# A change to a kernel

A Trainium2 kernel in Tile for eight cores. Each change is traced through the code before it is run; then its result is given, and at the end why.

## The inputs

From the reference program:

~~~python
D_MODEL = 2048
BATCH = 1
SEQ = 256
DEPTH = 2
N_EVEN = (DEPTH + 1) // 2
N_ODD = DEPTH // 2
D_FF = 256 * ((8 * D_MODEL + 3 * 256 - 1) // (3 * 256))
A_WIDTH = D_MODEL
A_CHUNK = 128
A_GROUP = 128
A_HEADS = A_WIDTH // A_GROUP
B_HEAD_DIM = 64
B_WIDTH = D_MODEL
B_HEADS = B_WIDTH // B_HEAD_DIM
B_GROUPS = 4
B_HPG = B_HEADS // B_GROUPS
B_STATE = 128
B_CONV = 4
B_CHUNK = 128
B_CONV_CH = B_WIDTH + 2 * B_GROUPS * B_STATE
AB_IN = 2 * A_WIDTH + B_WIDTH + B_CONV_CH + B_HEADS
AB_MIX = A_WIDTH + B_WIDTH
ATT_HEAD_DIM = 128
N_ATT_HEADS = D_MODEL // ATT_HEAD_DIM
D_HEADS = N_ATT_HEADS // 4
C_HEADS = N_ATT_HEADS - D_HEADS
C_WIDTH = C_HEADS * ATT_HEAD_DIM
D_WIDTH = D_HEADS * ATT_HEAD_DIM
CD_IN = 3 * (C_WIDTH + D_WIDTH)
CD_MIX = C_WIDTH + D_WIDTH
C_QBLOCK = 128
MOBA_BLOCK = 256
MOBA_TOPK = 3
MOBA_QSUB = 32
kernel_name = "hybrid_gmlp_ssd_stickbreak_moba_block"
~~~

The reference program's inputs, by name, type and shape, before any split over the cores:

~~~text
x: bfloat16 [1, 256, 2048]
c: bfloat16 [1, 2048]
norm_mix_g: bfloat16 [2, 2048]
norm_ffn_g: bfloat16 [2, 2048]
ada_w: bfloat16 [2, 2048, 12288]
ada_b: bfloat16 [2, 12288]
ffn_w_gate: bfloat16 [2, 2048, 5632]
ffn_w_up: bfloat16 [2, 2048, 5632]
ffn_w_down: bfloat16 [2, 5632, 2048]
ab_w_in: bfloat16 [1, 2048, 9248]
ab_w_out: bfloat16 [1, 4096, 2048]
gm_ln_g: bfloat16 [1, 2048]
gm_ln_b: bfloat16 [1, 2048]
gm_w_s: bfloat16 [1, 16, 128, 128]
gm_b_s: bfloat16 [1, 16, 128]
ssd_conv_w: bfloat16 [1, 4, 3072]
ssd_conv_b: bfloat16 [1, 3072]
ssd_dt_bias: bfloat16 [1, 32]
ssd_a_log: bfloat16 [1, 32]
ssd_d: bfloat16 [1, 32]
ssd_norm_g: bfloat16 [1, 2048]
cd_w_in: bfloat16 [1, 2048, 6144]
cd_w_out: bfloat16 [1, 2048, 2048]
moba_q_norm_g: bfloat16 [1, 128]
moba_k_norm_g: bfloat16 [1, 128]
~~~

## The kernel

This version passes the check below. Parts that the changes do not touch are left out, as marked.

~~~python
import numpy as np
import concourse.bass as bass
from concourse import mybir
BF = mybir.dt.bfloat16
F32 = mybir.dt.float32
ALU = mybir.AluOpType
AF = mybir.ActivationFunctionType
AX = mybir.AxisListType
G8 = [list(range(8))]
AXES = ("core_a", "core_b", "hbm")
D = 2048
EPS = 1e-6
NEG_BIG = -1e30
NAD = 6
SCALE = 128 ** -0.5
def input_shard_spec():
    return {
        "ffn_w_gate": (None, None, AXES),
        "ffn_w_up": (None, None, AXES),
        "ffn_w_down": (None, AXES, None),
        "cd_w_out": (None, AXES, None),
        "gm_w_s": (None, AXES, None, None),
# ... lines 23 to 33 left out
def kernel(tc, ins, outs):
    nc = tc.nc
    sp, act, dve, pe, pool_e = nc.sync, nc.scalar, nc.vector, nc.tensor, nc.gpsimd
    from contextlib import ExitStack
    es = ExitStack()
    with es:
# ... lines 40 to 44 left out
        def C(name, shape, dt=F32):
            return cst.tile(shape, dt, name=name)
        ALIAS = {"nsq": "sq", "xb": "vn", "fin": "vn2", "negt": "dg", "w_t": "vT", "wtt": "vsq",
# ... lines 48 to 50 left out
        ONE = {"xc", "cvt", "vT", "vsq", "guT", "szT", "xtok", "cbm", "xdt", "xw", "Ssb", "yo", "ytok", "yT", "yz", "ysq", "yzg",
               "yb", "vtk", "vn2", "ya2", "zt", "vn"}
        def W(name, shape, dt=F32):
            tag = ALIAS.get(name, name)
            return wk.tile(shape, dt, name=name, tag=tag, bufs=1 if tag in ONE else 2)
        def MM(name):
            return pmm.tile([128, 512], F32, name=name, tag="mm")
        def SM(name, shape=(128, 512), dt=F32):
            return psm.tile(list(shape), dt, name=name, tag="sm")
        pid = sp.partition_id()
        sp256 = sp.snap(pid * 256)
        sp128g = sp.snap((pid // 2) * 128)
        isd = pid // 6
# ... lines 64 to 69 left out
        def wdma(out, in_, cost=0.8):
            i = sp.dma_start(out=out, in_=in_)
            tot = 0.0
            for j in range(len(last) - 1, -1, -1):
                tot += last[j][1]
                if tot >= 2.9:
                    tc.add_manual_dep(i.ins, last[j][0].ins.name,
                                      mybir.DependencyInfo(mybir.DependencyClass.Sync, mybir.DependencyReason.DATA),
                                      reason="pace")
                    break
            last.append((i, cost))
            for _ in range(1):
                if small:
                    small.pop(0)()
            return i
        def wa(name):
            return wp.tile([128, 2048], BF, name=name, tag="wa", bufs=14)
        def wd(name):
            return wp.tile([128, 2048], BF, name=name, tag="wd", bufs=NAD)
        def kview(w2d):
            return w2d.rearrange("(k p) n -> p k n", p=128)
# ... lines 91 to 96 left out
        act.dma_start(out=V1[14:16, :], in_=ins["norm_ffn_g"][:, :])
        sp.dma_start(out=V1[0:12, :], in_=ins["ada_b"].rearrange("l (c d) -> (l c) d", c=6)[:, bass.ds(sp256, 256)])
        def later(out, in_):
            small.append(lambda: sp.dma_start(out=out, in_=in_))
        V2 = W("V2", [12, 256], BF)
        dve.memset(V2[:], 0.0)
        later(V2[0:1, :], ins["ssd_norm_g"][:, :])
        later(V2[1:5, :], ins["ssd_conv_w"][0][:, bass.ds(sp256, 256)])
        later(V2[11:12, 0:128], ins["moba_q_norm_g"][:, :])
        cbr = C("cbr", [1, 512], BF)
        later(cbr[:, 0:256], ins["ssd_conv_b"][:, bass.ds(sp256, 256)])
        for j in range(2):
            cs = slice(128 * j, 128 * j + 128)
# ... lines 110 to 124 left out
        for r in range(8):
            s_ = 1.0 if r >= 6 else 0.0
            tab[r] = [s_, 1 - s_, -(1 - s_) / 2, (1 - s_) / 2 + s_, s_ / 128, s_ * EPS + 1 - s_, 0, 0]
        seltab = nc.inline_tensor(tab, name="seltab")
        SEL = C("SEL", [128, 8])
        later(SEL[:], seltab[bass.ds(pid, 1), :].broadcast_to([128, 8]))
        ones_f = C("ones_f", [128, 128])
        dve.memset(ones_f[:], 1.0)
        id_f = C("id_f", [128, 128])
        pool_e.affine_select(out=id_f[:], in_=ones_f[:], pattern=[[-1, 128]], compare_op=ALU.is_equal,
                             fill=0.0, base=0, channel_multiplier=1)
        tri_f = C("tri_f", [128, 128])
        pool_e.affine_select(out=tri_f[:], in_=ones_f[:], pattern=[[1, 128]], compare_op=ALU.is_ge,
                             fill=0.0, base=0, channel_multiplier=-1)
        tri2 = C("tri2", [128, 128])
        pool_e.affine_select(out=tri2[:], in_=ones_f[:], pattern=[[-1, 128]], compare_op=ALU.is_ge,
                             fill=0.0, base=0, channel_multiplier=1)
        id_b = C("id_b", [128, 128], BF)
        tri_b = C("tri_b", [128, 128], BF)
        dve.tensor_copy(out=tri_b[:], in_=tri_f[:])
        dve.tensor_copy(out=id_b[:], in_=id_f[:])
        onec = C("onec", [128, 2], BF)
        dve.memset(onec[:], 1.0)
        one_row = C("one_row", [1, 128], BF)
        dve.memset(one_row[:], 1.0)
        mhalf = C("mhalf", [128, 4])
        dve.memset(mhalf[:], -0.5)
        L = {}
        def kview(w2d):
            return w2d.rearrange("(k p) n -> p k n", p=128)
        def load256(src, off, name, alloc):
            t = []
            for q in range(2):
                w = alloc(name)
                v = w[:].rearrange("p (k n) -> p k n", k=8)
                for e in range(2):
                    wdma(v[:, 4 * e:4 * e + 4, :], src[:, 8 * q + 4 * e:8 * q + 4 * e + 4, bass.ds(off, 256)])
                t.append(w)
            return t
        def ada_load(l, c):
            L["ada", l, c] = load256(kview(ins["ada_w"][l]), sp256 + c * 2048, "ada", wd)
        def gu_load(l):
            t = []
            gv = kview(ins["ffn_w_gate"][l])
            uv = kview(ins["ffn_w_up"][l])
            for q in range(8):
                w = wp.tile([128, 2, 1408], BF, name="wg", tag="wg", bufs=8)
                wdma(w[:, :, 0:704], gv[:, 2 * q:2 * q + 2, :], 1.1)
                wdma(w[:, :, 704:1408], uv[:, 2 * q:2 * q + 2, :], 1.1)
                t.append(w)
            L["gu", l] = t
        def down_load(l):
            t = []
            for i in range(6):
                w = wa("wdn")
                if i == 0:
                    wdma(w[64:128, :], ins["ffn_w_down"][l][0:64, :])
                else:
                    wdma(w[:], ins["ffn_w_down"][l][128 * i - 64:128 * i + 64, :], 1.6)
                t.append(w)
            L["down", l] = t
        ada_load(0, 1)
        ada_load(0, 0)
        abw = kview(ins["ab_w_in"][0])
        L["xs"] = load256(abw, sp256 + 6144, "abw", wa)
        t = []
        for q in range(2):
            w = wa("abw")
            v = w[:].rearrange("p (k s n) -> p k s n", k=8, s=2)
            for s_ in range(2):
                wdma(v[:, :, s_, :], abw[:, 8 * q:8 * q + 8, bass.ds(sp128g + 8192 + 512 * s_, 128)], 1.5)
            t.append(w)
        L["bc"] = t
        wdt = C("wdt", [128, 16, 4], BF)
        wdma(wdt[:], abw[:, :, bass.ds(sp4 + 9216, 4)])
        L["v"] = load256(abw, sp256 + 2048, "abw", wa)
        L["u"] = load256(abw, sp256, "abw", wa)
        L["z"] = load256(abw, sp256 + 4096, "abw", wa)
        L["about"] = []
        for kt in range(4):
            w = wa("abo")
            off = (2048 if kt >= 2 else 0) + 128 * (kt % 2)
            wdma(w[:], ins["ab_w_out"][0][bass.ds(sp256 + off, 128), :], 1.6)
            L["about"].append(w)
        while small:
            small.pop(0)()
        for c in (2, 4, 3):
            ada_load(0, c)
        gu_load(0)
        down_load(0)
        ada_load(0, 5)
        for c in (1, 0):
            ada_load(1, c)
        cdw = kview(ins["cd_w_in"][0])
        L["k"] = load256(cdw, cdk + 1536, "cdw", wa)
        L["q"] = load256(cdw, cdq, "cdw", wa)
        L["vv"] = load256(cdw, cdv + 3072, "cdw", wa)
        L["cdout"] = []
        for i in range(2):
            w = wa("cdo")
            wdma(w[:], ins["cd_w_out"][0][128 * i:128 * i + 128, :], 1.6)
            L["cdout"].append(w)
        for c in (2, 4, 3):
            ada_load(1, c)
        gu_load(1)
        down_load(1)
        ada_load(1, 5)
        ugf, ug, rd, lnx, ybx = [], [], [], [], []
        for h in range(2):
            ugf.append(C(f"ug{h}", [128, 8, 130]))
            ug.append(ugf[h][:].bitcast(BF))
            rd.append(C(f"rd{h}", [128, 8, 256], BF))
        lnx = [C("lnx", [128, 8, 4])]
        ybx = [C("ybx", [128, 8, 2])]
        cc = es.enter_context(tc.collective(replica_groups=G8, sems=22,
                                            shared_outs=[t_[:] for t_ in ugf + rd + lnx + ybx]))
        es.enter_context(tc.manual_schedule(engines={mybir.EngineType.PE, mybir.EngineType.Pool, mybir.EngineType.DVE,
                                                   mybir.EngineType.Activation}))
        sem_i = [0]
        def send(dst, src, **kw):
            s_ = cc.sems[sem_i[0]]
            sem_i[0] += 1
            inc = cc.remote_dma_broadcast_einops(dst, src, remote_sem=s_, **kw)
            cc.wait_inc(s_, inc, acquire=[dst])
        def take(gen, n):
            for _ in range(n):
                if next(gen, "end") == "end":
                    return
                yield
        def weave(dense, *sides):
            sides = list(sides)
            for _ in dense:
                for g in list(sides):
                    if next(g, "end") == "end":
                        sides.remove(g)
        def drain(*gens):
            gens = list(gens)
            while gens:
                for g in list(gens):
                    if next(g, "end") == "end":
                        gens.remove(g)
        def seq(*gens):
            for g in gens:
                yield from g
        pc = SM("pc", [128, 512], BF)
        pe.transpose(pc[:, 0:16], cT[:], id_b[0:16, 0:16])
        cact = C("cact", [128, 16], BF)
        cth = C("cth", [128, 16])
        chf = C("chf", [128, 16])
        act.preload_act_table_set("gelu_apprx_tanh_and_others")
        act.activation(out=cth[:], in_=pc[:, 0:16], func=AF.Tanh, scale=0.5)
        dve.tensor_scalar(out=chf[:], in0=pc[:, 0:16], scalar1=0.5, scalar2=None, op0=ALU.mult)
        dve.scalar_tensor_tensor(out=cact[:], in0=cth[:], scalar=1.0, in1=chf[:], op0=ALU.add, op1=ALU.mult)
        vec1 = C("vec1", [128, 2, 16])
        pv = SM("pv", [128, 512], BF)
        for j in range(2):
            pe.transpose(pv[:, 16 * j:16 * j + 16], V1[:, 128 * j:128 * j + 128], id_b[0:16, 0:16])
        dve.tensor_copy(out=vec1[:], in_=pv[:, 0:32].rearrange("p (j n) -> p j n", j=2))
        xo = C("xo", [128, 2, 256])
        for h in range(2):
            px = SM("px", [128, 512], BF)
            for j in range(2):
                pe.transpose(px[:, 128 * j:128 * j + 128], xt[:, h, 128 * j:128 * j + 128], id_b[:])
            dve.tensor_copy(out=xo[:, :, 128 * h:128 * h + 128],
                            in_=px[:, 0:256].rearrange("p (j t) -> p j t", j=2))
        mods = C("mods", [128, 2, 6, 2])
        gsc = C("gsc", [128, 2, 2, 2])
        gate1 = C("gate1", [128, 2, 2, 2])
        def ada_mm(l, c):
            t = L["ada", l, c]
            ps = SM("pada")
            for j in range(2):
                for k in range(16):
                    pe.matmul(ps[:, j:j + 1], t[k // 8][:, (k % 8) * 256 + 128 * j:(k % 8) * 256 + 128 * j + 128],
                              cact[:, k:k + 1], start=(k == 0), stop=(k == 15))
                yield
            dve.tensor_tensor(out=mods[:, l, c, :].unsqueeze(2), in0=ps[:, 0:2].unsqueeze(2),
                              in1=vec1[:, :, 6 * l + c:6 * l + c + 1], op=ALU.add)
            w = 1 if c >= 3 else 0
            if c % 3 == 1:
                row = 12 + 2 * w + l
                dve.scalar_tensor_tensor(out=gsc[:, l, w, :].unsqueeze(2), in0=mods[:, l, c, :].unsqueeze(2), scalar=1.0,
                                         in1=vec1[:, :, row:row + 1], op0=ALU.add, op1=ALU.mult)
            elif c % 3 == 2:
                dve.tensor_scalar(out=gate1[:, l, w, :], in0=mods[:, l, c, :], scalar1=1.0, scalar2=None, op0=ALU.add)
        def norm_send(l, w, h):
            ts = slice(128 * h, 128 * h + 128)
            payf = W("pay", [128, 130])
            pay = payf[:].bitcast(BF)
            sq = W("nsq", [128, 2, 128], BF)
            dve.tensor_scalar(out=pay[:, 0:128], in0=xo[:, 0, ts], scalar1=gsc[:, l, w, 0:1], scalar2=None, op0=ALU.mult)
            act.activation(out=sq[:], in_=xo[:, :, ts], func=AF.Square)
            act.mul(out=pay[:, 129:257], in_=xo[:, 1, ts], mul=gsc[:, l, w, 1:2])
            for j in range(2):
                dve.tensor_copy(out=pay[:, 129 * j + 128:129 * j + 129], in_=mods[:, l, 3 * w, j:j + 1])
            yield
            ps = SM("pns")
            for j in range(2):
                pe.matmul(ps[:, 0:1], sq[:, j, :], onec[:, 0:1], start=(j == 0), stop=(j == 1))
            dve.tensor_copy(out=payf[:, 129:130], in_=ps[:, 0:1])
            send(ugf[h][:], payf[:], repeat="R p f -> S p R f")
        drain(ada_mm(0, 1))
        drain(ada_mm(0, 0))
        for h in range(2):
            drain(norm_send(0, 0, h))
        vec2 = C("vec2", [128, 2, 12])
        cdiag = C("cdiag", [128, 4, 4, 128], BF)
        h4f = C("h4f", [128, 12])
        an = C("an", [128, 4])
        dskip = C("dskip", [128, 4, 128], BF)
        wT = C("wT", [128, 2, 128], BF)
        half_row = C("half_row", [1, 256], BF)
        dve.memset(half_row[:], 0.5)
        def mixer_consts():
            pv2 = SM("pv2", [128, 512], BF)
            for j in range(2):
                pe.transpose(pv2[:, 16 * j:16 * j + 12], V2[:, 128 * j:128 * j + 128], id_b[0:12, 0:12])
            dve.tensor_copy(out=vec2[:], in_=pv2[:, 0:32].rearrange("p (j n) -> p j n", j=2)[:, :, 0:12])
            for t in range(4):
                for k in range(4):
                    col = vec2[:, t, 1 + k:2 + k] if t < 2 else vec2[:, t - 2, 6 + k:7 + k]
                    dve.tensor_scalar(out=cdiag[:, t, k, :], in0=id_b[:], scalar1=col, scalar2=0.5, op0=ALU.mult,
                                      op1=ALU.mult)
        def mixer_consts2():
            for hd in range(4):
                dve.tensor_scalar(out=dskip[:, hd, :], in0=id_b[:], scalar1=h4f[:, 8 + hd:9 + hd], scalar2=None,
                                  op0=ALU.mult)
            pw = SM("pw", [128, 512], BF)
            for j in range(2):
                pe.transpose(pw[:, 128 * j:128 * j + 128], gws[:, j, :], id_b[:])
            for j in range(2):
                dve.tensor_tensor(out=wT[:, j, :], in0=pw[:, 128 * j:128 * j + 128], in1=tri_f[:], op=ALU.mult)
            yield
        NEGB = C("NEGB", [128, 128], BF)
        gqk = C("gqk", [128, 1])
        zcol = C("zcol", [128, 1])
        def attn_consts():
            t = W("negt", [128, 128])
            dve.scalar_tensor_tensor(out=t[:], in0=id_f[:], scalar=SEL[:, 1:2], in1=tri2[:],
                                     op0=ALU.mult, op1=ALU.subtract)
            dve.tensor_scalar(out=NEGB[:], in0=t[:], scalar1=1.0, scalar2=NEG_BIG, op0=ALU.add, op1=ALU.mult)
            dve.tensor_tensor(out=gqk[:], in0=vec2[:, 0, 11:12], in1=vec2[:, 1, 11:12], op=ALU.mult)
            dve.tensor_scalar(out=gqk[:], in0=gqk[:], scalar1=SEL[:, 0:1], scalar2=SEL[:, 1:2], op0=ALU.mult, op1=ALU.add)
            dve.memset(zcol[:], 0.0)
        def rsq_col(src_ap, n, scale, eps, name):
            t = W(name + "t", [128, n])
            dve.tensor_scalar(out=t[:], in0=src_ap, scalar1=scale, scalar2=eps, op0=ALU.mult, op1=ALU.add)
            r = W(name + "r", [128, n])
            pool_e.tensor_tensor(out=r[:], in0=t[:], in1=mhalf[:, 0:n], op=ALU.pow)
            return r
        def bc_diag(col):
            dg = W("dg", [128, 128])
            dve.tensor_scalar(out=dg[:], in0=id_f[:], scalar1=col, scalar2=None, op0=ALU.mult)
            return dg
        def bc_mm(dg):
            ps = SM("pbc")
            pe.matmul(ps[:, 0:128], ones_f[:], dg[:], start=True, stop=True)
            return ps
        def rs_begin(h):
            ss = W("nss", [128, 1])
            dve.tensor_reduce(out=ss[:], in_=ugf[h][:, :, 129:130].rearrange("p r o -> p (r o)"), axis=AX.X, op=ALU.add)
            r = rsq_col(ss[:], 1, 1.0 / D, EPS, "nr")
            return r, bc_diag(r[:])
        def rs_end(dg):
            ps = bc_mm(dg)
            bc = W("nbc", [128, 128])
            act.copy(out=bc[:], in_=ps[:, 0:128])
            return bc
        def mv(h, k, n=129):
            return ug[h][:, k // 2, 129 * (k % 2):129 * (k % 2) + n]
        def scaled(ps, n, bc):
            pv_ = ps[:, 0:129 * n].rearrange("p (n f) -> p n f", n=n)
            t = W("ev", [128, 3, 128])
            dve.tensor_tensor(out=t[:, 0:n, :], in0=pv_[:, :, 0:128], in1=bc[:].unsqueeze(1).broadcast_to([128, n, 128]),
                              op=ALU.mult)
            sh = W("evs", [128, 3])
            act.copy(out=sh[:, 0:n].unsqueeze(2), in_=pv_[:, :, 128:129])
            return t, sh
        def fin2(ps, bc, out, func=AF.Identity):
            t, sh = scaled(ps, 2, bc)
            for j in range(2):
                act.activation(out=out[:, j, :], in_=t[:, j, :], func=func, bias=sh[:, j:j + 1])
        def proj2(h, wt, name, out):
            ps = MM(name)
            for j in range(2):
                for k in range(16):
                    c0 = (k % 8) * 256 + 128 * j
                    pe.matmul(ps[:, 129 * j:129 * j + 129], wt[k // 8][:, c0:c0 + 128], mv(h, k),
                              start=(k == 0), stop=(k == 15))
                yield
            out.append(ps)
        def out_proj(h, kts, split):
            src = W("a2as", [128, 16, 128], BF)
            banks = [MM("po") for _ in range(4)]
            def mm(g, m, i):
                wt, mvv = kts[i]
                p0 = 64 if mvv.shape[0] == 64 else 0
                c0 = (4 * g + m) * 128
                pe.matmul(banks[g][:, 128 * m:128 * m + 128], wt[p0:128, c0:c0 + 128], mvv,
                          start=(i == 0 and (m == 0 or split == 0)), stop=(i == len(kts) - 1 and (m == 3 or split == 0)))
            for g in range(4):
                for m in range(4):
                    for i in range(split):
                        mm(g, m, i)
                if split:
                    yield
            for g in range(4):
                for m in range(4):
                    for i in range(split, len(kts)):
                        mm(g, m, i)
                o = src[:, 4 * g:4 * g + 4, :].rearrange("p a t -> p (a t)")
                if g % 2 == 0:
                    act.copy(out=o, in_=banks[g][:])
                else:
                    dve.tensor_copy(out=o, in_=banks[g][:])
                yield
            send(rd[h][:].rearrange("p r (j t) -> p r j t", j=2), src[:].rearrange("p (s j) t -> p s j t", j=2),
                 rearrange="R p S j t -> S p R j t")
        def resid(l, w, h):
            ps = SM("pred")
            for r in range(8):
                pe.matmul(ps[:, 0:256], id_b[:], rd[h][:, r, :], start=(r == 0), stop=(r == 7))
            ts = slice(128 * h, 128 * h + 128)
            for j in range(2):
                dve.scalar_tensor_tensor(out=xo[:, j, ts], in0=ps[:, 128 * j:128 * j + 128],
                                         scalar=gate1[:, l, w, j:j + 1], in1=xo[:, j, ts], op0=ALU.mult, op1=ALU.add)
            yield
        def chain(l, w, h, delay):
            for _ in range(delay):
                yield
            yield from resid(l, w, h)
            yield from norm_send(l + w, 1 - w, h)
        S = dict(r=[None] * 2, bc=[None] * 2)
        xraw = C("xraw", [128, 4, 259], BF)
        dve.memset(xraw[:, :, 0:3], 0.0)
        def need(d, *keys):
            while not all(k in d for k in keys):
                yield
        def ab_xs(h):
            S["r"][h], dg = rs_begin(h)
            o = []
            yield from proj2(h, L["xs"], "pxs", o)
            S["bc"][h] = rs_end(dg)
            fin2(o[0], S["bc"][h], xraw[:, 0:2, 3 + 128 * h:131 + 128 * h])
        def ab_bc(h):
            o = []
            yield from proj2(h, L["bc"], "pbc", o)
            fin2(o[0], S["bc"][h], xraw[:, 2:4, 3 + 128 * h:131 + 128 * h])
        def ab_dt():
            dve.tensor_copy(out=h4f[:], in_=h4[:])
            pd = SM("pdt")
            for k in range(16):
                pe.matmul(pd[:, 8:12], mv(0, k)[:, 128:129].broadcast_to([128, 128]), wdt[:, k, :],
                          start=(k == 0), stop=(k == 15))
            dtb2 = W("dtb2", [128, 4])
            dve.tensor_tensor(out=dtb2[:], in0=pd[:, 8:12], in1=h4f[:, 0:4], op=ALU.add)
            for h in range(2):
                for k in range(16):
                    pe.matmul(pd[:, 4 * h:4 * h + 4], mv(h, k, 128), wdt[:, k, :], start=(k == 0), stop=(k == 15))
            dtr = W("dtr", [128, 2, 4])
            for h in range(2):
                dve.scalar_tensor_tensor(out=dtr[:, h, :], in0=pd[:, 4 * h:4 * h + 4], scalar=S["r"][h][:], in1=dtb2[:],
                                         op0=ALU.mult, op1=ALU.add)
            S["dtr"] = dtr
            yield
        def hold(key, name):
            def f(h):
                S[key, h] = []
                yield from proj2(h, L[key], name, S[key, h])
            return f
        ab_v, ab_u = hold("v", "pv1"), hold("u", "pu")
        vT = W("vT", [128, 2, 2, 128], BF)
        vsq = W("vsq", [128, 2, 2, 128], BF)
        gu = W("guT", [128, 2, 2, 128], BF)
        sz = W("szT", [128, 2, 2, 128], BF)
        def ab_v_act():
            for h in range(2):
                fin2(S["v", h][0], S["bc"][h], vT[:, h], AF.Gelu_apprx_tanh)
            act.activation(out=vsq[:], in_=vT[:], func=AF.Square)
            S["vsq"] = True
            return
            yield
        def ab_u_act():
            for h in range(2):
                fin2(S["u", h][0], S["bc"][h], gu[:, h], AF.Gelu_apprx_tanh)
            S["gu"] = True
            return
            yield
        def ab_z(h):
            o = []
            yield from proj2(h, L["z"], "pz", o)
            zt = W("zt", [128, 2, 128])
            t, sh = scaled(o[0], 2, S["bc"][h])
            dve.tensor_tensor(out=t[:, 0:2, :], in0=t[:, 0:2, :], in1=sh[:, 0:2].unsqueeze(2).broadcast_to([128, 2, 128]),
                              op=ALU.add)
            act.activation(out=zt[:], in_=t[:, 0:2, :], func=AF.Tanh, scale=0.5)
            dve.scalar_tensor_tensor(out=sz[:, h], in0=zt[:], scalar=1.0, in1=t[:, 0:2, :], op0=ALU.add, op1=ALU.mult)
            S["sz", h] = True
        def ssd():
            yield from need(S, "dtr")
            xc = W("xc", [128, 4, 256], BF)
            cvt = W("cvt", [128, 4, 256], BF)
            for b in range(2):
                pcv = SM("pcv")
                for t in (2 * b, 2 * b + 1):
                    o = pcv[:, 256 * (t % 2):256 * (t % 2) + 256]
                    for k in range(4):
                        pe.matmul(o, cdiag[:, t, k, :], xraw[:, t, k:k + 256], start=(k == 0), stop=False)
                    pe.matmul(o, cbr[:, 128 * t:128 * t + 128], half_row[:], start=False, stop=True)
                o = cvt[:, 2 * b:2 * b + 2, :].rearrange("p t n -> p (t n)")
                act.activation(out=o, in_=pcv[:], func=AF.Tanh)
# ... lines 536 to 563 left out
            for h in range(2):
                ts = slice(128 * h, 128 * h + 128)
                pe.matmul(pcb[:, ts], xc[:, 2, ts], xc[:, 3, ts], start=True, stop=True)
            cbm = W("cbm", [128, 2, 128], BF)
            dve.tensor_tensor(out=cbm[:], in0=pcb[:, 0:256].rearrange("p (h t) -> p h t", h=2),
# ... lines 569 to 577 left out
            M = [None, None]
# ... lines 579 to 618 left out
            for h in range(2):
                for hd in range(4):
                    cs = slice(256 * h + 64 * hd, 256 * h + 64 * hd + 64)
                    pe.matmul(py[:, cs], M[h][:, hd, :], xdt[:, h, hd, :], start=True, stop=False)
                    pe.matmul(py[:, cs], dskip[:, hd, :], xtok[:, cs], start=False, stop=True)
            ytok = W("ytok", [128, 512], BF)
            dve.tensor_copy(out=ytok[:, 0:256], in_=py[:, 0:256])
# ... lines 626 to 641 left out
            for h in range(2):
                yield from need(S, ("sz", h))
                dve.scalar_tensor_tensor(out=yz[:, h], in0=yT[:, h], scalar=0.5, in1=sz[:, h], op0=ALU.mult, op1=ALU.mult)
                act.activation(out=ysq[:, h], in_=yz[:, h], func=AF.Square)
# ... lines 646 to 668 left out
        def gmlp():
            yield from need(S, "vsq")
            yield
            ps = SM("plns")
# ... lines 673 to 706 left out
            yield
            yield from need(S, "gu")
            pm = SM("pmix")
            for h in range(2):
                for j in range(2):
                    cs = slice(128 * j, 128 * j + 128)
                    o = pm[:, 256 * h + 128 * j:256 * h + 128 * j + 128]
                    pe.matmul(o, vn[:, h, cs], wT[:, j, :], start=True, stop=False)
                    pe.matmul(o, one_row[:], bs[:, cs], start=False, stop=True)
            ya = W("ya2", [128, 2, 2, 128], BF)
            dve.tensor_tensor(out=ya[:].rearrange("p h j t -> p (h j t)"), in0=pm[:],
                              in1=gu[:].rearrange("p h j t -> p (h j t)"), op=ALU.mult)
            S["ya"] = ya
        def ab_out(h):
            kts = [(L["about"][j], S["ya"][:, h, j, :]) for j in range(2)]
            kts += [(L["about"][2 + j], S["yb"][:, h, j, :]) for j in range(2)]
            yield from out_proj(h, kts, 2)
        acts = [None, None]
        GROUPS = ((0, 1, 2), (5, 6, 7), (3, 4), (8, 9, 10))
        def up_evac(h, tiles, ps, bc, sg, a):
            n = len(tiles)
            t, sh = scaled(ps, n, bc)
            for i, c in enumerate(tiles):
                if c <= 5:
                    act.activation(out=sg[64:128, c, :], in_=t[0:64, i, :], func=AF.Silu, bias=sh[0:64, i:i + 1])
                if c <= 4:
                    act.activation(out=sg[0:64, c + 1, :], in_=t[64:128, i, :], func=AF.Silu, bias=sh[64:128, i:i + 1])
                if c >= 5:
                    p0 = 64 if c == 5 else 0
                    dve.scalar_tensor_tensor(out=a[p0:128, c - 5, :], in0=t[p0:128, i, :], scalar=sh[p0:128, i:i + 1],
                                             in1=sg[p0:128, c - 5, :], op0=ALU.add, op1=ALU.mult)
        def ffn_up(l, h, kouter):
            r, dg = rs_begin(h)
            bc = None
            sg = W("sgt", [128, 6, 128], BF)
            a = W("act", [128, 6, 128], BF)
            acts[h] = a
            def mm(ps, i, c, k, start, stop):
                pe.matmul(ps[:, 129 * i:129 * i + 129], L["gu", l][k // 2][:, k % 2, 128 * c:128 * c + 128], mv(h, k),
                          start=start, stop=stop)
            if kouter:
                banks = [MM("pgu") for _ in range(4)]
                for k in range(16):
                    for ps, tiles in zip(banks, GROUPS):
                        for i, c in enumerate(tiles):
                            mm(ps, i, c, k, k == 0 and i == 0, k == 15 and i == len(tiles) - 1)
                    if k == 3:
                        bc = rs_end(dg)
                    if k % 2 == 1:
                        yield
                for ps, tiles in zip(banks, GROUPS):
                    up_evac(h, tiles, ps, bc, sg, a)
            else:
                for tiles in GROUPS:
                    ps = MM("pgu")
                    for i, c in enumerate(tiles):
                        for k in range(16):
                            mm(ps, i, c, k, k == 0, k == 15)
                        if i < len(tiles) - 1:
                            yield
                    if bc is None:
                        bc = rs_end(dg)
                    up_evac(h, tiles, ps, bc, sg, a)
                    yield
        def ffn_down(l, h):
            kts = [(L["down", l][i], acts[h][64 if i == 0 else 0:128, i, :]) for i in range(6)]
            yield from out_proj(h, kts, 3)
        kall = C("kall", [128, 2, 256], BF)
        vtok = [C(f"vtok{h}", [128, 2, 128], BF) for h in range(2)]
        A = [dict(), dict()]
        def cd_proj(h):
            s = A[h]
            ts = slice(128 * h, 128 * h + 128)
            r, dg = rs_begin(h)
            o = []
            yield from proj2(h, L["k"], "pk", o)
            bc = rs_end(dg)
            qk = W("qk", [128, 4, 128], BF)
            fin2(o[0], bc, qk[:, 2:4, :])
            yield from proj2(h, L["q"], "pq", o)
            fin2(o[1], bc, qk[:, 0:2, :])
            sq = W("qksq", [128, 4, 128], BF)
            act.activation(out=sq[:], in_=qk[:], func=AF.Square)
            s["sq"], s["qk"] = sq, qk
            yield from proj2(h, L["vv"], "pvv", o)
            vr = W("vraw", [128, 2, 128], BF)
            fin2(o[2], bc, vr)
            s["vr"] = vr
        def attn(h):
            s = A[h]
            ts = slice(128 * h, 128 * h + 128)
            yield from need(s, "sq")
            yield
            ps = SM("pqs")
# ... lines 801 to 803 left out
            qsc, qsh, qsn = W("qsc", [128, 2]), W("qsh", [128, 2]), W("qsn", [128, 2])
            dve.tensor_scalar(out=qsn[:], in0=r4[:, 0:2], scalar1=-SCALE, scalar2=None, op0=ALU.mult)
            dve.tensor_scalar(out=qsc[:], in0=r4[:, 0:2], scalar1=SCALE, scalar2=None, op0=ALU.mult)
            dve.tensor_scalar(out=qsh[:], in0=r4[:, 0:2], scalar1=0.5 * SCALE, scalar2=None, op0=ALU.mult)
            dgs = [bc_diag(r4[:, 2 + i:3 + i]) for i in range(2)]
            yield
            for i in range(2):
                pb = bc_mm(dgs[i])
                dve.scalar_tensor_tensor(out=kall[:, i, ts], in0=s["qk"][:, 2 + i, :], scalar=gqk[:], in1=pb[:, 0:128],
                                         op0=ALU.mult, op1=ALU.mult)
            yield from need(s, "vr")
            pt = SM("pvt2", [128, 512], BF)
            for i in range(2):
                pe.transpose(pt[:, 128 * i:128 * i + 128], s["vr"][:, i, :], id_b[:])
            act.copy(out=vtok[h][:].rearrange("p i t -> p (i t)"), in_=pt[:, 0:256])
            K = 128 * (h + 1)
            pls = []
            for i in range(2):
                pl = SM("plog")
                pls.append(pl)
                pe.matmul(pl[:, 0:K], s["qk"][:, i, :], kall[:, i, 0:K], start=True, stop=False)
                pe.matmul(pl[:, K - 128:K], id_b[:], NEGB[:], start=False, stop=True)
            th = W("keep", [128, 2, 256])
            mx = W("mx", [128, 2])
            e_t = W("e_t", [128, 2, 256])
            sm = W("smx", [128, 2])
            for i in range(2):
                act.activation(out=th[:, i, 0:K], in_=pls[i][:, 0:K], func=AF.Tanh, scale=qsh[:, i:i + 1])
                dve.tensor_reduce(out=mx[:, 1 - i:2 - i], in_=pls[1 - i][:, 0:K], axis=AX.X, op=ALU.max)
            nmx = W("nmx", [128, 2])
            dve.scalar_tensor_tensor(out=nmx[:], in0=mx[:], scalar=-1e20, in1=qsn[:], op0=ALU.max, op1=ALU.mult)
            for i in range(2):
                act.activation(out=e_t[:, i, 0:K], in_=pls[i][:, 0:K], func=AF.Exp, scale=qsc[:, i:i + 1],
                               bias=nmx[:, i:i + 1], accum_out=sm[:, i:i + 1])
            R = W("R", [128, 2, 260])
            dve.memset(R[:, :, K:K + 1], 1.0)
            dve.tensor_scalar(out=th[:, :, 0:K], in0=th[:, :, 0:K], scalar1=SEL[:, 2:3], scalar2=SEL[:, 3:4],
                              op0=ALU.mult, op1=ALU.add)
            zb = zcol[:].broadcast_to([128, K])
            for i in range(2):
                dve.tensor_tensor_scan(out=R[:, i, 0:K][:, ::-1], data0=th[:, i, 0:K][:, ::-1], data1=zb, initial=1.0,
                                       op0=ALU.mult, op1=ALU.add)
            dve.tensor_scalar(out=sm[:], in0=sm[:], scalar1=SEL[:, 1:2], scalar2=None, op0=ALU.add)
            dve.reciprocal(out=sm[:], in_=sm[:])
            dve.tensor_scalar(out=sm[:], in0=sm[:], scalar1=SEL[:, 0:1], scalar2=None, op0=ALU.mult)
            dve.tensor_tensor(out=th[:, :, 0:K], in0=R[:, :, 1:K + 1], in1=R[:, :, 0:K], op=ALU.subtract)
            w_t = W("w_t", [128, 2, 256], BF)
            wv = w_t[:, :, 0:K]
            for i in range(2):
                dve.scalar_tensor_tensor(out=wv[:, i, :], in0=e_t[:, i, 0:K], scalar=sm[:, i:i + 1], in1=th[:, i, 0:K],
                                         op0=ALU.mult, op1=ALU.add)
            for _ in range(5):
                yield
            pt = SM("pwt", [128, 512], BF)
            nb = h + 1
            for i in range(2):
                for b in range(nb):
                    o = (i * nb + b) * 128
                    pe.transpose(pt[:, o:o + 128], wv[:, i, 128 * b:128 * b + 128], id_b[:])
            wtt = W("wtt", [128, 512], BF)
            dve.tensor_copy(out=wtt[:, 0:256 * nb], in_=pt[:, 0:256 * nb])
            yield
            po = SM("pyo2")
            for i in range(2):
                for b in range(nb):
                    o = (i * nb + b) * 128
                    pe.matmul(po[:, 128 * i:128 * i + 128], vtok[b][:, i, :], wtt[:, o:o + 128],
                              start=(b == 0), stop=(b == nb - 1))
            y = W("yat", [128, 2, 128], BF)
            act.copy(out=y[:].rearrange("p i t -> p (i t)"), in_=po[:, 0:256])
            s["y"] = y
        def cd_out(h):
            yield from out_proj(h, [(L["cdout"][i], A[h]["y"][:, i, :]) for i in range(2)], 0)
        def final(h, delay):
            for _ in range(delay):
                yield
            yield from resid(1, 1, h)
            xb = W("xb", [128, 2, 128], BF)
            dve.tensor_copy(out=xb[:], in_=xo[:, :, 128 * h:128 * h + 128])
            yield
            pf = SM("pfin", [128, 512], BF)
            for j in range(2):
                pe.transpose(pf[:, 128 * j:128 * j + 128], xb[:, j, :], id_b[:])
            fin = W("fin", [128, 128])
            act.copy(out=fin[:].bitcast(BF), in_=pf[:, 0:256])
            send(ugf[h][:, :, 0:128], fin[:], repeat="R p f -> S p R f")
            sp.dma_start(out=outs[0][0][128 * h:128 * h + 128, :].rearrange("p (r f) -> p r f", r=8),
                         in_=ug[h][:, :, 0:256])
        def take(gen, n):
            for _ in range(n):
                if next(gen, "end") == "end":
                    return
                yield
        mixer_consts()
        sd, gm = ssd(), gmlp()
        weave(seq(ab_xs(0), ab_xs(1), ab_bc(0), ab_bc(1), ab_dt(), mixer_consts2()))
        weave(seq(ab_v(0), ab_v(1)), sd)
        while "exp" not in S:
            next(sd)
        act.preload_act_table_set("gelu_apprx_tanh_and_others")
        weave(seq(ab_v_act(), ab_u(0), ab_u(1), ab_u_act()), sd)
        weave(seq(ab_z(0), ab_z(1), ada_mm(0, 2), ada_mm(0, 4), ada_mm(0, 3)), sd, gm)
        drain(gm)
        o0 = ab_out(0)
        weave(take(o0, 4), sd)
        while "yb" not in S:
            next(sd, None)
        drain(o0)
        c0, c1 = chain(0, 0, 0, 3), chain(0, 0, 1, 1)
        weave(ab_out(1), c0)
        drain(c0)
        def ffn_stage(l, n1, n0, f):
            act.preload_act_table_set("silu_and_others")
            weave(ffn_up(l, 0, False), n1)
            drain(n1)
            weave(ffn_down(l, 0))
            weave(ffn_up(l, 1, False), f, n0)
            weave(ffn_down(l, 1), f, n0)
        f = seq(ada_mm(0, 5), ada_mm(1, 1), ada_mm(1, 0))
        c0 = chain(0, 1, 0, 5)
        ffn_stage(0, c1, c0, f)
        drain(f, c0)
        attn_consts()
        act.preload_act_table_set("exp_and_others")
        a0, a1 = attn(0), attn(1)
        c1 = chain(0, 1, 1, 1)
        weave(cd_proj(0), c1)
        drain(c1)
        f = seq(ada_mm(1, 2), ada_mm(1, 4), ada_mm(1, 3))
        weave(take(a0, 4))
        weave(cd_proj(1), a0)
        drain(a0)
        weave(cd_out(0), a1)
        c0 = chain(1, 0, 0, 6)
        weave(f, a1, c0)
        drain(a1)
        c1 = chain(1, 0, 1, 1)
        weave(cd_out(1), c0)
        drain(c0)
        f0 = final(0, 5)
        ffn_stage(1, c1, f0, ada_mm(1, 5))
        drain(f0)
        drain(final(1, 0))
~~~

## The check

Each version is built for the chip and then run in the instruction-level simulator with its race detector on. The run must end, and the outputs must be finite and agree with the reference within bounds. A version can fail by a data race, a semaphore race, a deadlock, NaN or inf, wrong values, a read of memory that it has not written, or a refusal by the build. The simulator fills memory that was never written with NaN and refuses most reads of bytes that still belong to an earlier tile. Tile gives a tile its slot at its first write; tiles of one tag take their slots in the order in which the code first writes them, while other ready work may be reordered; a deadlock over slots is found when the kernel is built. The race detector takes semaphore waits and drains, with what follows from them, as order. Queue order serves between TensorE's matmuls and transposes, except in the row-tile case below; on another engine it does not order a compute instruction's write after an earlier compute instruction's read, whatever the distance. It also counts as data races, when nothing orders them, two engines on one PSUM bank and 32-partition quadrant, reads included; two matmuls from different row tiles of one tiling mode into one bank and quadrant; and two Pool instructions in which different Q7 cores both read or both write the same 16 partitions, the cores being counted from each operand's start partition. A wait on an engine's compute instruction covers its earlier compute instructions. Most reads of SBUF or PSUM bytes last written under another tensor's name are refused, padding included.

## Change 1, to the kernel above

~~~diff
--- before.py
+++ after.py
@@ -198,8 +198,8 @@
         wdt = C("wdt", [128, 16, 4], BF)
         wdma(wdt[:], abw[:, :, bass.ds(sp4 + 9216, 4)])
         L["v"] = load256(abw, sp256 + 2048, "abw", wa)
+        L["z"] = load256(abw, sp256 + 4096, "abw", wa)
         L["u"] = load256(abw, sp256, "abw", wa)
-        L["z"] = load256(abw, sp256 + 4096, "abw", wa)
         L["about"] = []
         for kt in range(4):
             w = wa("abo")
@@ -314,9 +314,10 @@
             sq = W("nsq", [128, 2, 128], BF)
             dve.tensor_scalar(out=pay[:, 0:128], in0=xo[:, 0, ts], scalar1=gsc[:, l, w, 0:1], scalar2=None, op0=ALU.mult)
             act.activation(out=sq[:], in_=xo[:, :, ts], func=AF.Square)
-            act.mul(out=pay[:, 129:257], in_=xo[:, 1, ts], mul=gsc[:, l, w, 1:2])
+            dve.tensor_scalar(out=pay[:, 129:257], in0=xo[:, 1, ts], scalar1=gsc[:, l, w, 1:2], scalar2=None, op0=ALU.mult)
             for j in range(2):
                 dve.tensor_copy(out=pay[:, 129 * j + 128:129 * j + 129], in_=mods[:, l, 3 * w, j:j + 1])
+            yield
             yield
             ps = SM("pns")
             for j in range(2):
@@ -422,9 +423,17 @@
                 c0 = (4 * g + m) * 128
                 pe.matmul(banks[g][:, 128 * m:128 * m + 128], wt[p0:128, c0:c0 + 128], mvv,
                           start=(i == 0 and (m == 0 or split == 0)), stop=(i == len(kts) - 1 and (m == 3 or split == 0)))
+            if split and kts[0][1].shape[0] == 64:
+                for g in range(4):
+                    for m in range(4):
+                        mm(g, m, 0)
+                yield
+                lo = 1
+            else:
+                lo = 0
             for g in range(4):
                 for m in range(4):
-                    for i in range(split):
+                    for i in range(lo, split):
                         mm(g, m, i)
                 if split:
                     yield
@@ -448,11 +457,10 @@
             for j in range(2):
                 dve.scalar_tensor_tensor(out=xo[:, j, ts], in0=ps[:, 128 * j:128 * j + 128],
                                          scalar=gate1[:, l, w, j:j + 1], in1=xo[:, j, ts], op0=ALU.mult, op1=ALU.add)
-            yield
         def chain(l, w, h, delay):
             for _ in range(delay):
                 yield
-            yield from resid(l, w, h)
+            resid(l, w, h)
             yield from norm_send(l + w, 1 - w, h)
         S = dict(r=[None] * 2, bc=[None] * 2)
         xraw = C("xraw", [128, 4, 259], BF)
@@ -877,7 +885,7 @@
         def final(h, delay):
             for _ in range(delay):
                 yield
-            yield from resid(1, 1, h)
+            resid(1, 1, h)
             xb = W("xb", [128, 2, 128], BF)
             dve.tensor_copy(out=xb[:], in_=xo[:, :, 128 * h:128 * h + 128])
             yield
@@ -901,8 +909,9 @@
         while "exp" not in S:
             next(sd)
         act.preload_act_table_set("gelu_apprx_tanh_and_others")
-        weave(seq(ab_v_act(), ab_u(0), ab_u(1), ab_u_act()), sd)
-        weave(seq(ab_z(0), ab_z(1), ada_mm(0, 2), ada_mm(0, 4), ada_mm(0, 3)), sd, gm)
+        weave(seq(ab_v_act(), ab_z(0)), sd)
+        weave(seq(ab_z(1), ab_u(0), ab_u(1), ab_u_act()), sd, gm)
+        weave(seq(ada_mm(0, 2), ada_mm(0, 4), ada_mm(0, 3)), sd, gm)
         drain(gm)
         o0 = ab_out(0)
         weave(take(o0, 4), sd)
@@ -930,10 +939,9 @@
         weave(cd_proj(0), c1)
         drain(c1)
         f = seq(ada_mm(1, 2), ada_mm(1, 4), ada_mm(1, 3))
-        weave(take(a0, 4))
         weave(cd_proj(1), a0)
         drain(a0)
-        weave(cd_out(0), a1)
+        drain(cd_out(0))
         c0 = chain(1, 0, 0, 6)
         weave(f, a1, c0)
         drain(a1)
~~~

### Trace

**Step 1. The hunks.**
- Loads: `L["z"]` is issued before `L["u"]`; tag `wa`, 14 slots.
- `norm_send`: the second half of `pay` moves from ScalarE to VectorE, and one `yield` is added.
- `out_proj`: with a 64-row first operand, all i=0 matmuls go first over the four `mm` banks.
- `resid` loses its `yield`; `chain` and `final` call it plainly.
- Stage AB: order v_act, z(0), z(1), u(0), u(1), u_act, ada.
- Attention: the four early steps of `a0` go, and `cd_out(0)` is drained without `a1`.

**Step 2. Do the swapped loads strand a slot?** xs 2, bc 2, v 2, z 2, u 2, about 4 make 14 tiles, the tag's whole count. The first `wdn` waits for a release by the xs, bc or v matmuls, which precede the z and u matmuls on TensorE. Each name still reads its own list. Closed.

**Step 3. Is the new `pay` write legal and complete?** `pay` is a bf16 view of 130 fp32 words, so 260 elements. Writes: 0..127, 129..256, 128 and 257, and word 129 = elements 258, 259. All 260 are covered. Start 129 is byte 258, a multiple of two, which the Trainium skill's SBUF page on operand starts allows. The operands are one SBUF tensor and a `[128,1]` fp32 scalar. Only `sq` stays on ScalarE, and its reader comes two yields later. The tile framework makes the waits.

**Step 4. Does the reordered accumulation lose a partial sum?** In `ffn_down`, split=3 and `acts[h][64:128, 0, :]` has 64 rows, so `lo = 1`. In bank g, m=0 i=0 has start=True and clears the bank's bits; m=1,2,3 i=0 have start=False, find clear bits and overwrite. The second loop adds i=1,2, the third i=3,4,5; stop falls on i=5, m=3. No second start touches the bank, as the Trainium skill's PSUM page requires of groups sharing a bank. For `ab_out` the shape is 128, so `lo = 0` and the loops are as before; `cd_out` has split 0 and short-circuits.

Row tiles: all 16 early matmuls use rows 64..127, one row tile. The later ones use all 128 rows, so they are not another row tile of the same mode. The four banks are first written in order 0, 1, 2, 3; earlier `pgu` tiles have their evacuations earlier in the code. Closed.

**Step 5. Is `resid` still iterated anywhere?** It is now an ordinary function, and its two printed callers drop `yield from`. A chain emits resid and the `pay` writes together, then yields twice before `pns`. In `final` the `xb` copy follows resid's write of `xo` on VectorE, with a tracked dependency.

**Step 6. Stage AB counts.** Old steps for `sd`: 4 + 10 = 14. New: 2 + 6 + 6 = 14. `gm` gets 12 instead of 10, but idles at `need(S, "gu")` until `ab_u_act` runs after the sixth yield of the second weave. `drain(gm)` comes after that, so it ends. `("sz", 0)` and `("sz", 1)` are set before `while "yb" not in S`. Held `mm` banks: v's two are evacuated before z(0); u's two are held at the end. The peak is below the four that `out_proj` holds. Tanh and Gelu follow the same table preload. Hidden lines of `ssd` and `gmlp` set their own PSUM holdings, so that part cannot be counted here.

**Step 7. Does `a0` beside `cd_proj(1)` run out of `dg` slots?** Tag `dg` has two slots. Dense step 1: `rs_begin(1)` writes one `dg`, read only by `rs_end` in dense step 3. `a0` step 1 passes `need` and yields. After dense step 2, `a0` step 2 writes `dgs[0]` and `dgs[1]`, if the left-out three lines hold no yield. So three live tiles want two slots, and `dgs[1]` waits on VectorE for `bc_mm(dg)` of `rs_end`, which the code writes later.

Is that a cycle? TensorE's work before that `bc_mm` is proj2 of k, the `pqs` sums, then `bc_mm` itself. It needs the `dg` already written, `ones_f`, and an `sm` slot; `pqs` is read before `dgs` in VectorE's order. None of this needs a VectorE instruction behind `dgs[1]`. TensorE advances, the slot is released, and VectorE resumes. The wait points forward in the code but not round, given per-engine order, which is how the manual schedule names its engines.

**Step 8. Other double holdings there.** `qk(1)` is first written in dense step 3, before `a0` step 3 reads `qk(0)`. With two slots both live; the left-out alias lines could narrow this. Even with one slot, ScalarE would wait for the `plog` matmuls, which need `kall` from VectorE and not a later ScalarE result. Closed either way.

**Step 9. `a1` beside `f`.** `pada` stays live across two yields while `a1` step 3 needs `pbc` twice, `pt`, then two `plog`. `pbc` and `pt` readers precede in the code, so the lasting need is pada + 2 = 3 banks. The `sm` slot count is left out; four of eight banks go to `mm` at least. Three out of a possible four fits.

**Step 10. Values needed by `c0`.** Delay 6 meets exactly f's 6 yields, so resid(1,0,0) runs in `weave(cd_out(1), c0)`, after `gate1[1,0]`, `gsc[1,1]` and `mods[1,3]` are written. `A[0]["y"]` exists before `drain(cd_out(0))`.

**Step 11. Remote buffers.** `ugf[0]` is rewritten only after rd arrives from every core, and each core sends that after its u and z results for that half. The swap keeps this. Send order is alike on all cores, and the printed sends do not change in number.

**Step 12. Weighing.** No printed line yields a certain fault. The riskiest new access is `dgs[1]` on a full tag `dg`, closed by `bc = rs_end(dg)` being reachable on TensorE without it. Remaining doubt is slot deadlock in the left-out pool counts. The forecast is a pass.

Verdict before the run: it passes the check (chance of passing: 77 in 100).

### Result

The version read memory that it had not written, or went out of bounds.

~~~text
concourse.bass_interp.WorkerFailure: Worker process crashed during simulation: 1 (exit code 1), 2 (exit code 1), 3 (exit code 1), 4 (exit code 1)
Worker 1 raised RuntimeError: Attempt to read data for sbuf tensor mods_402 (id: 111) accessed memory that's uninitialized
(The other workers' errors are in this exception's `raised`, and on stderr.)
~~~

## Trying a fix

Worker 1 read unwritten bytes of `mods_402`, the `mods` tile; the message names no column. `f = seq(ada_mm(0, 5), ada_mm(1, 1), ada_mm(1, 0))` yields six times, so the write of `mods[:, 1, 0, :]` is emitted at its seventh advance. In `weave(ffn_up(l, 1, False), f, n0)` each pass advances `f`, then `c0 = chain(0, 1, 0, 5)`. Passes 1 to 5 of `c0` are delay. Formerly pass 6 emitted resid and pass 7 the reads of `norm_send(1, 0, 0)`, behind the write. Removing resid's `yield` puts those reads into pass 6, before the write. With `f` left where it is in the weave, the repair must put them in pass 7 or later: a delay of 6 does so without restoring the yield for every caller. The other printed chains start after their `mods` are written, and `final` reads none.

~~~diff
--- before.py
+++ after.py
@@ -930,5 +930,5 @@
             weave(ffn_down(l, 1), f, n0)
         f = seq(ada_mm(0, 5), ada_mm(1, 1), ada_mm(1, 0))
-        c0 = chain(0, 1, 0, 5)
+        c0 = chain(0, 1, 0, 6)
         ffn_stage(0, c1, c0, f)
         drain(f, c0)
~~~

In pass 7 `f` emits the write of `mods[:, 1, 0, :]` and ends, then `c0` emits resid and the reads, so tracking orders them. The send falls in pass 9 of the 11 passes of `ffn_up`, still before `ffn_down(0, 1)`. `pred` no longer overlaps a held `pada`, so the `sm` need does not grow. What remains is a fault in the later attention stage or in left-out lines that the crash hid; a pass is likely. Chance of passing: 86 in 100.

The patched version passed the check.

The run confirms that a delay of 6 closes the fault; it was not run on a chip. The patch cures it: with `f` where it is in the weave, pass 7 is the earliest that works. It gives up the step that the change had saved in this one chain. Ending `resid` with its `yield` again, and calling it with `yield from` again, would also serve. "The other printed chains start after" is wrong of `chain(1, 0, 0, 6)`: its delay runs beside `f`, and only its reads come later.

## Why change 1 failed

The deciding rule is that instructions are recorded in the order in which the generators are resumed, and a read can depend only on a write recorded before it. Before the change the `yield` that ended `resid` supplied that order. It would be just as wrong on a chip: VectorE would copy whatever bytes lay there into the shift columns of `pay`, which are then sent, though no chip run shows it.

The trace in hindsight. Step 5 saw that a "chain emits resid and the `pay` writes together", but it checked only the callers of `resid` and the `xb` copy. It did not ask whether the writes of `mods` and `gsc` still come first.

Step 10 made the right count for `chain(1, 0, 0, 6)`. The sister case `chain(0, 1, 0, 5)` was visited by no step. There the delay of 5 is one short of `f`'s six yields, so the reads come in pass 6, before `f`'s final resume in pass 7.

Writing out `f`'s seven resumes against `n0`'s six, from the printed `ada_mm`, `chain` and `weave`, shows it. Step 12's "No printed line yields a certain fault" is therefore false. So is its choice of `dgs[1]` as the riskiest new access, and its remaining doubt about slots does not cover this fault. The patched version passed with the slot use of steps 2, 6 and 7 untouched, and their counts stand on recount.

To carry over. When a change adds, moves or removes a yield in a generator woven with others, recount for every call the resume on which each value is written and the resume on which it is first read, remembering that the code after a generator's last yield needs one more resume.
